# A change to a kernel

A Trainium2 kernel in Tile. Each change is traced through the code before it is run; then its result is given, and at the end why.

## The inputs

From the reference program:

~~~python
D_MODEL = 1024
BATCH = 1
SEQ = 512
DEPTH = 1
CTX_LEN = 256
GRID_W = 64
CHUNK = 64
EPS = 1e-6
GLA_HEADS = 4
GLA_DK = 64
GLA_DV = 128
GLA_INNER = GLA_HEADS * GLA_DV
GLA_RANK = 16
GLA_GATE_NORM = 16.0
SSD_HEADS = 8
SSD_P = 64
SSD_N = 64
SSD_GROUPS = 2
SSD_INNER = SSD_HEADS * SSD_P
SSD_CONV_DIM = SSD_INNER + 2 * SSD_GROUPS * SSD_N
CONV_K = 3
D_MIX = GLA_INNER + SSD_INNER
D_FF = -(-8 * D_MODEL // (3 * 256)) * 256
PROJ_SIZES = (GLA_HEADS * GLA_DK, GLA_HEADS * GLA_DK, GLA_INNER, GLA_INNER, 2 * GLA_RANK,
              SSD_INNER, SSD_CONV_DIM, 2 * SSD_HEADS)
D_IN_PROJ = sum(PROJ_SIZES)
PROJ_SPLITS = tuple(int(s) for s in np.cumsum(PROJ_SIZES)[:-1])
DEPTH_2 = 2
N_BRANCH = 4
BRANCH_WIDTH = 256
HEAD_DIM = 64
N_HEADS = BRANCH_WIDTH // HEAD_DIM
MLA_Q_RANK = 256
MLA_KV_RANK = 128
MLA_NOPE_DIM = 64
MLA_ROPE_DIM = 32
MLA_V_DIM = BRANCH_WIDTH // N_HEADS
ROPE_BASE = 10000.0
CONV_CH = BRANCH_WIDTH
CONV_WIDTH = 31
FORGET_BIAS_INIT = 3.0
TOP_K = 2
def setup_inputs(seed=0):
    out = dict(first_inputs(seed))
    for name, value in second_inputs(seed + 1).items():
        if name != "x":
            out[name + "_2"] = value
    return out
def setup_inputs(seed=0):
    import zlib
    import numpy as np
    out = dict(_drawn_inputs(seed))
    spreads = {}
    factors = {'conv_b': 4.02,
     'gla_bg_f': 2.769,
     'gla_bg_b': 2.969,
     'b_gate_2': 8.0,
     'b_forget_2': 56.232,
     'mla_q_norm_2': 8.0,
     'mla_kv_norm_2': 8.0,
     'conv_b_2': 6.546,
     'conv_ln_g_2': 7.291,
     'conv_ln_b_2': 8.0,
     'b_router_group_2': 4.623,
     'b_router_expert_2': 6.121}
    for name, (base, spread) in spreads.items():
        noise = np.random.default_rng([zlib.crc32(name.encode()), seed]).standard_normal(out[name].shape)
        drawn = base * np.exp(spread * noise) if base else spread * noise
        out[name] = jnp.asarray(drawn.astype(out[name].dtype))
    for name, factor in factors.items():
        out[name] = (out[name] * factor).astype(out[name].dtype)
    return out
~~~

## The kernel

This version passes the check below. Parts that the changes do not touch are left out, as marked.

~~~python
from contextlib import ExitStack, nullcontext
import numpy as np
import concourse.bass as bass
import concourse.tile as tile
from concourse import mybir
F32 = mybir.dt.float32
F32R = mybir.dt.float32r
BF = mybir.dt.bfloat16
I32 = mybir.dt.int32
AF = mybir.ActivationFunctionType
OP = mybir.AluOpType
AX = mybir.AxisListType.X
PSUM = bass.MemoryType.PSUM
DRAM = bass.MemoryType.DRAM
D = 1024
T = 512
TC = 256
TA = T + TC
NEG = -1.0e30
FF = 2816
NFT = FF // 128
# ... lines 22 to 27 stand in the diff
        self.parts = []
        self.n = 0
    def add(self, name, a):
        a = np.ascontiguousarray(a)
        self.at[name] = self.n
        self.parts.append(a)
        self.n += a.shape[-1]
def per_part(v):
    return np.asarray(v).reshape(-1, 128).T
def kpack(w):
    k, n = w.shape
# ... lines 39 to 41 left out
def pack(i):
    i = {k: np.asarray(v) for k, v in i.items()}
    a = {}
    a["x"] = i["x"].reshape(T, D)
    a["ctx"] = i["ctx"].reshape(TC, D)
    a["cT"] = np.ascontiguousarray(np.stack([per_part(i["c"][0]), per_part(i["c_ctx"])], axis=2))
    w = kpack(i["w_mod"][0]).reshape(128, 8, 24, 256).transpose(2, 0, 1, 3)
    a["wmod"] = np.ascontiguousarray(w).reshape(24, 128, 2048)
    wi = kpack(i["w_in"][0])
    q, k, v, r, lr, z, xbc, dt = np.split(wi, np.cumsum([256, 256, 512, 512, 32, 512, 768])[:7], axis=2)
    lrdt = np.concatenate([lr, dt], axis=2)
    units = [xbc[:, :, 0:256], xbc[:, :, 256:512], xbc[:, :, 512:768], lrdt, k, v[:, :, :256], v[:, :, 256:], q,
             r[:, :, :256], r[:, :, 256:], z[:, :, :256], z[:, :, 256:]]
    a["win"] = flat(units)
    wg = np.zeros((32, 512), np.float32)
# ... lines 57 to 64 left out
    wd = kpack(i["w_down"][0])
    a["wdn"] = flat([wd[:, 11 * s + k0:11 * s + k1, 512 * h:512 * h + 512]
                     for s in range(2) for h in range(2) for k0, k1 in ((0, 4), (4, 8), (8, 11))])
    C0, C1, C2 = consts()
    V = C1
# ... lines 70 to 79 left out
    V = C2
    for l in range(2):
        g = lambda n: i[n + "_2"][l]
        w = kpack(g("w_in"))
        cq, ckv, kr, sb, cv, fx, ff, gt = np.split(w, np.cumsum([256, 128, 32, 768, 512, 768, 4])[:7], axis=2)
        swp = lambda m: np.concatenate([m[..., 16:], m[..., :16]], axis=-1)
        units = [cq]
# ... lines 87 to 98 left out
        wb = [kpack(m) for m in g("w_branch")]
# ... lines 100 to 103 left out
        ge = np.concatenate([g("w_exp_gate").reshape(32, 8, 128, 256), g("w_exp_up").reshape(32, 8, 128, 256)], axis=3)
        a[f"weg{l}"] = np.ascontiguousarray(ge.transpose(0, 2, 1, 3)).reshape(32, 128, 4096)
        de = g("w_exp_down").reshape(32, 2, 128, 1024)
# ... lines 107 to 120 left out
    R = Cols()
# ... lines 122 to 131 left out
    a["rows"] = np.concatenate(R.parts)
    return a, (C0, C1, C2), R
def consts():
# ... lines 135 to 137 left out
    C0, C1, C2 = Cols(), Cols(), Cols()
    C0.add("ident", (r == c).astype(f))
    C0.add("ones", np.ones((128, 128), f))
    C0.add("mnb", np.where(r >= c, 0, NEG).astype(f))
    C1.add("trif", (r <= c).astype(f))
    C1.add("trib", (r >= c).astype(f))
    C1.add("mnf", np.where(r <= c, 0, NEG).astype(f))
    C1.add("mgl", ((r < c) + 2.0 * (r == c)).astype(f))
    s = np.zeros((128, 2), f)
    for g in range(4):
        s[32 * g, 0] = 1
        s[32 * g + 1, 1] = 1
    C1.add("sel", s)
    C1.add("selb", np.repeat(s[:, :1], 128, axis=1))
    C1.add("hm", np.stack([(p < 64), (p >= 64)], axis=1).astype(f))
# ... lines 153 to 159 stand in the diff
    C2.add("sgn", np.where(p % 32 < 16, -1.0, 1.0).reshape(128, 1).astype(f))
    return C0, C1, C2
class K:
    def __init__(self, tc, aps, out, C, R, dbg=None):
        self.tc, self.nc, self.i, self.out = tc, tc.nc, aps, out
        self.R, self.C, self.dbg = R, C, dbg
        self.ct = {}
        self.es = ExitStack()
        self.cst = self.es.enter_context(tc.tile_pool(name="cst", bufs=1))
        self.wraw = self.es.enter_context(tc.tile_pool(name="wraw", bufs=3))
        self.wsp = self.es.enter_context(tc.tile_pool(name="wsp", bufs=6))
        self.small = self.es.enter_context(tc.tile_pool(name="small", bufs=3))
        self.xp = self.es.enter_context(tc.tile_pool(name="xp", bufs=1, reuse_waits="tile"))
        self.consts(0, self.cst)
    def pair(self):
        return [self.xp.tile([128, 8, T], F32R, name=n) for n in ("xH", "xL")]
    def dump(self, name, ap):
        if self.dbg is not None and name in self.dbg:
            self.nc.gpsimd.dma_start(self.dbg[name], ap)
    def flat_ap(self, name, off, p, n):
        t = self.i[name]
        return bass.AP(tensor=t.tensor, offset=t.offset + off, ap=[[n, p], [1, n]])
    def load(self, name, off, n):
        R = self.wraw.tile([128, 2048], F32, name="R")
        self.last = self.nc.sync.dma_start(R[:, :n], self.flat_ap(name, off, 128, n))
        return R
    def row(self, name, off, n, p=128):
        t = self.i["rows"]
        return bass.AP(tensor=t.tensor, offset=t.offset + self.R.at[name] + off, ap=[[0, p], [1, n]])
# ... lines 189 to 196 left out
    def con(self, name, n=128):
        return self.vec(name, 0, n)
    def split(self, ap, n, lo=None):
        nc = self.nc
        H = self.wsp.tile([128, 512], F32R, name="H")
        L = self.wsp.tile([128, 512], F32R, name="L")
# ... lines 203 to 205 left out
    def mm3(self, out, aH, aL, bH, bL, first, last):
        mm = self.nc.tensor.matmul
        mm(out, aH, bH, start=first, stop=False)
        mm(out, aH, bL, start=False, stop=False)
        mm(out, aL, bH, start=False, stop=last)
    def held(self, R, kt, w, WH, WL, lo=None):
# ... lines 212 to 219 left out
    def halves(self, R, kt, w, lo=None):
        v = R[:, :kt * w].rearrange("p (k w) -> p k w", w=w)
        hk = 512 // w
        res = []
        for k0 in range(0, kt, hk):
            k1 = min(kt, k0 + hk)
            H, L = self.split(R[:, k0 * w:k1 * w], (k1 - k0) * w, lo and lo[k0 // hk])
            Hv, Lv = (t[:, :(k1 - k0) * w].rearrange("p (k w) -> p k w", w=w) for t in (H, L))
            res += [(Hv[:, k - k0], Lv[:, k - k0]) for k in range(k0, k1)]
        return res
    def o1(self, R, kt, w, cts, toks, alloc, evac, lo=None):
        self.o1_s(self.halves(R, kt, w, lo), kt, cts, toks, alloc, evac)
    def o1_s(self, ks, kt, cts, toks, alloc, evac):
        for ci, (c0, m) in enumerate(cts):
# ... lines 234 to 240 left out
    def o2a(self, R, kt, w, tts, alloc, evac, lo=None):
        self.o2a_s(self.halves(R, kt, w, lo), kt, tts, alloc, evac, 0, w)
    def o2a_s(self, ks, kt, tts, alloc, evac, c0, n):
        for (xH, xL), t, to in tts:
# ... lines 245 to 260 left out
        R = self.load(name, off, n * 512)
        for H, L in self.halves(R, n, 512):
# ... lines 263 to 269 left out
        for k, (H, L) in enumerate(ks, k0):
# ... lines 271 to 275 left out
        for _ in range(3):
# ... lines 277 to 282 left out
        for _ in range(3):
# ... lines 284 to 291 left out
        R = k.load("wmod", u * 128 * 2048, 2048)
        p = self.bank()
        Rv = R.rearrange("p (k w) -> p k w", w=256)
        for kt in range(8):
# ... lines 296 to 302 left out
        rows = []
# ... lines 304 to 334 left out
def block1_start(k):
    tc, nc = k.tc, k.nc
    V, A, G = nc.vector, nc.scalar, nc.gpsimd
    i = k.i
    xtp = k.xtp
    hH, hL = k.pair()
    cH = xtp.tile([128, 8, TC], F32R, name="cH")
    cL = xtp.tile([128, 8, TC], F32R, name="cL")
    with ExitStack() as es:
        P = lambda name, bufs, **kw: es.enter_context(tc.tile_pool(name=name, bufs=bufs, reuse_waits="tile", **kw))
        pp = P("pp", 2, space=PSUM)
        ps = P("ps", 2, space=PSUM)
        mp, m1 = P("mod", 2), P("mod1", 1)
# ... lines 348 to 357 left out
        def tokens(n):
            ts = ((0, 1), (2, 3), (4, 5), ())[n]
            for t in ts:
                nc.sync.dma_start(xin[t], (i["x"] if t < 4 else i["ctx"])[128 * (t % 4):128 * (t % 4) + 128])
            for t in ts:
                A.activation(junk, xin[t], AF.Square, accum_out=ss[:, t:t + 1])
            if ts:
                c = slice(ts[0], ts[1] + 1)
                V.tensor_scalar(ss[:, c], ss[:, c], 1.0 / D, 1e-6, op0=OP.mult, op1=OP.add)
                k.rsqrt(rst[:, c], ss[:, c], 2)
                A.activation(xin[ts[0]], xin[ts[0]], AF.Copy, scale=rst[:, ts[0]:ts[0] + 1])
                V.tensor_scalar(xin[ts[1]], xin[ts[1]], rst[:, ts[1]:ts[1] + 1], None, op0=OP.mult)
# ... lines 370 to 373 left out
        for kt in range(8):
            p = pp.tile([128, TA], F32, name="bk2", bufs=3)
            for t in range(6):
                nc.tensor.transpose(p[:, t * 128:t * 128 + 128], xin[t][:, kt * 128:kt * 128 + 128], k.con("ident"))
# ... lines 378 to 388 left out
def block1_mixer(k, hl, hc):
    tc, nc = k.tc, k.nc
    V, A, G = nc.vector, nc.scalar, nc.gpsimd
    mm = nc.tensor.matmul
    i = k.i
    ident = k.con("ident")
    with ExitStack() as es:
        P = lambda name, bufs, **kw: es.enter_context(tc.tile_pool(name=name, bufs=bufs, reuse_waits="tile", **kw))
# ... lines 397 to 401 left out
        off = 0
# ... lines 403 to 418 left out
        sm = lambda name, n=16: one.tile([128, 6, n], F32, name=name)
# ... lines 420 to 436 left out
            wg = ep.tile([32, 512], F32, name="wg")
# ... lines 438 to 443 left out
                xp = cvp.tile([128, 10, 66], F32, name="xp")
# ... lines 445 to 477 left out
                    q = pp.tile([128, TA], F32, name="tq", bufs=1)
# ... lines 479 to 571 left out
            rt = k.xtp.tile([128, 4, 512], F32, name="rt", tag="cH")
# ... lines 573 to 657 left out
        pv = rb()
# ... lines 659 to 663 left out
        rv = nc.values_load(fi[0:1, 0:1], min_val=0, max_val=8192)
        with tc.If(rv > 0):
            with tc.For_i(0, 128, 1) as it:
                ci = one.tile([128, 2, 2, 4], F32, name="ci")
# ... lines 668 to 695 left out
        k.xr = k.es.enter_context(tc.tile_pool(name="xrp", bufs=1, side="right", reuse_waits="tile")).tile([128, 4, D], F32, name="xr")
# ... lines 697 to 727 left out
            py = ps.tile([128, 512], F32, name="py", bufs=2)
# ... lines 729 to 802 left out
        for kt in range(8):
# ... lines 804 to 812 left out
                pw = [ps.tile([128, 512], F32, name="py", bufs=2), ps.tile([128, 512], F32, name="py", bufs=2),
                      md.bank(), ps.tile([128, 512], F32, name="psy")]
        off = k.o2b_part("wout", 0, 4, oH, oL, 0, pw, 0, 8)
    return oH, oL, pw, off
def block1_tail(k, oH, oL, pw, off):
    tc, nc = k.tc, k.nc
    V, A, G = nc.vector, nc.scalar, nc.gpsimd
    i = k.i
    xr = k.xr
    with ExitStack() as es:
        es.enter_context(k.mpool)
        P = lambda name, bufs, **kw: es.enter_context(tc.tile_pool(name=name, bufs=bufs, reuse_waits="tile", **kw))
        one, two = P("one", 1), P("two", 2)
        ident = k.con("ident")
# ... lines 827 to 829 left out
        def evac(half, first=True, last=True):
# ... lines 831 to 840 left out
            v, w, rs = (two.tile([128, 1], F32, name=n, bufs=4) for n in ("rv", "rw", "rr"))
# ... lines 842 to 852 left out
        off = k.o2b_part("wout", off, 4, oH, oL, 0, pw, 4, 8)
# ... lines 854 to 887 left out
        first = [k.load("wff", f * 128 * 2048, 2048) for f in range(2)]
        w0 = [k.xtp.tile([128, 8, 256], F32R, name=n) for n in ("cH", "cL")]
        first = [k.held(first[0], 8, 256, *w0), k.halves(first[1], 8, 256)]
# ... lines 891 to 900 left out
        off = 0
# ... lines 902 to 940 left out
        self.st = {}
# ... lines 942 to 945 left out
    def half(self, t, h):
        k = self.k
        if t not in self.st:
            self.st[t] = k.small.tile([128, 2, 6], F32, name="bst", bufs=4)
        k.nc.vector.bn_stats(self.st[t][:, h], k.xr[:, t, 512 * h:512 * h + 512])
    def finish(self, t):
        self.apply(t, *self.stats(t))
    def stats(self, t):
        k, nc = self.k, self.k.nc
        V, A, G = nc.vector, nc.scalar, nc.gpsimd
        small = lambda name, n=1: k.small.tile([128, n], F32, name=name, bufs=4)
        v, w, r, n = small("lnv"), small("lnw"), small("lnr"), small("lnn")
        st = self.st.pop(t)
# ... lines 959 to 976 left out
        V, A, G = nc.vector, nc.scalar, nc.gpsimd
# ... lines 978 to 985 left out
    V, A, G = nc.vector, nc.scalar, nc.gpsimd
# ... lines 987 to 990 left out
    for yd in k.yd:
# ... lines 992 to 995 left out
    G.dma_start(pi, bass.AP(tensor=t.tensor, offset=t.offset, ap=[[0, 128], [1, T]]))
# ... lines 997 to 999 left out
    V.tensor_scalar(n, n, 12582912.0, None, op0=OP.subtract)
# ... lines 1001 to 1006 left out
    lim = 3.1415925
# ... lines 1008 to 1011 left out
    V.tensor_scalar(n, a, float(np.pi), None, op0=OP.is_gt)
# ... lines 1013 to 1016 left out
    V.tensor_copy(k.oneb, k.con("ones"))
# ... lines 1018 to 1024 left out
        pv = p.rearrange("p (c t) -> p c t", c=4)
# ... lines 1026 to 1028 left out
def layer_mix(k, l):
    tc, nc = k.tc, k.nc
    V, A, G = nc.vector, nc.scalar, nc.gpsimd
    mm = nc.tensor.matmul
    i, xr = k.i, k.xr
    ident = k.con("ident")
    with ExitStack() as es:
        P = lambda name, bufs, **kw: es.enter_context(tc.tile_pool(name=name, bufs=bufs, reuse_waits="tile", **kw))
# ... lines 1037 to 1046 left out
        s1 = P("s1", 1)
        xH, xL = k.pair()
# ... lines 1049 to 1054 left out
        off = 0
# ... lines 1056 to 1073 left out
        gb = s1.tile([128, 2, 36], F32, name="gb")
# ... lines 1075 to 1088 left out
        hb = s1.tile([128, 32], F32, name="hb")
# ... lines 1090 to 1098 left out
        pick = s1.tile([128, 4], BF, name="pick")
# ... lines 1100 to 1115 left out
        for kt in range(8):
# ... lines 1117 to 1155 left out
        def qkv(v, lo=None):
# ... lines 1157 to 1172 left out
        A.activation(fa[fr], krf[fr], AF.Abs, bias=bfc)
        A.activation(fa[fr], fa[fr], AF.Exp, scale=-1.0)
        A.activation(fa[fr], fa[fr], AF.Ln, bias=1.0)
        V.tensor_scalar(fm[fr], krf[fr], bfc, 0.0, op0=OP.add, op1=OP.min)
        V.tensor_sub(fa[fr], fa[fr], fm[fr])
        G.memset(one[fr], 1.0)
        V.tensor_tensor_scan(fs[fr], one[fr], fa[fr], 0.0, op0=OP.mult, op1=OP.add)
# ... lines 1180 to 1185 left out
        R = k.load(f"mla{l}", 0, 1536)
        conv(8)
        qt, kt = k.big([4, 512]), k.big([4, 512])
# ... lines 1189 to 1232 left out
        pv = pbank()
# ... lines 1234 to 1240 left out
        pr = pbank()
# ... lines 1242 to 1342 left out
        for kt in range(8):
# ... lines 1344 to 1351 left out
        wt, rt = ptt(), ptt()
        wg = wt[:, :288].rearrange("p (k n) -> p k n", n=36)
# ... lines 1354 to 1358 left out
        def settle(t):
            pl = (pbank if t % 2 else obank)()
            for h in range(2):
# ... lines 1362 to 1364 left out
                xT = tgt()
# ... lines 1366 to 1385 left out
        for c in range(4):
            R = k.load(f"wo{l}", c * 128 * 2048, 2048)
            if c < 2:
                k.o2a(R, 8, 256, mt, bank, oev(c))
            elif c == 2:
                ks.append(k.held(R, 8, 256, k.big([8, 256], F32R), k.big([8, 256], F32R)))
            else:
                ks.append(k.halves(R, 8, 256))
        for t in range(4):
            for c in (2, 3):
                k.o2a_s(ks[c - 2], 8, mt[t:t + 1], bank, oev(c), 0, 256)
            if t:
                settle(t - 1)
        settle(3)
        k.dump(f"xm{l}", xr)
def layer_moe(k, l):
    tc, nc = k.tc, k.nc
    V, A, G = nc.vector, nc.scalar, nc.gpsimd
    mm = nc.tensor.matmul
# ... lines 1405 to 1439 stand in the diff
            V.scalar_tensor_tensor(oh, oh, -100.0, it[:, None, 0:n].to_broadcast([128, 4, n]), op0=OP.mult, op1=OP.add)
            mi = rt([4], "mi")
            V.tensor_reduce(mi, oh, axis=AX, op=OP.min)
            V.tensor_tensor(oh, oh, mi[:, :, None].to_broadcast([128, 4, n]), op=OP.is_equal)
        bc = lambda a, n: a[:, :, None].to_broadcast([128, 4, n])
        og, gm = rt([4, 4], "og"), rt([4], "gm")
# ... lines 1446 to 1452 stand in the diff
        m1, m2 = rt([4], "m1"), rt([4], "m2")
        M = [rt([4, 32], "M0"), rt([4, 32], "M1")]
        first(se, 32, M[0], m1)
        V.scalar_tensor_tensor(se, M[0], 2 * NEG, se, op0=OP.mult, op1=OP.add)
# ... lines 1457 to 1632 stand in the diff
        def combine(ST, y, ln=None):
            for t in range(4):
                for h in range(2):
                    p = gb()
                    for b in range(2):
                        mm(p, ST[:, 128 * t:128 * t + 128], y[:, b, h], start=b == 0, stop=b == 1)
                    x = xr[:, t, 512 * h:512 * h + 512]
                    if ln is None:
                        V.tensor_add(x, x, p)
                    else:
                        V.scalar_tensor_tensor(x, x, 0.0, p, op0=OP.add, op1=OP.add, accum_out=ln.sums(t, h))
                if ln:
# ... lines 1645 to 1662 stand in the diff
                n = nc.sync.dma_start(ya[:, j], yd[T * j + 128 * t:T * j + 128 * t + 128])
                for put in puts:
# ... lines 1665 to 1747 stand in the diff
def body(tc, aps, out, C, R, dbg=None):
    k = K(tc, aps, out, C, R, dbg)
    nc = k.nc
    with k.es:
        dp = k.es.enter_context(tc.tile_pool(name="dp", bufs=1, space=DRAM))
        k.xd = [dp.tile([T, D], F32, name=f"xd{l}") for l in range(2)]
        k.yd = [dp.tile([2 * T, D], F32, name=f"yd{l}") for l in range(2)]
        if aps.get("x1") is None:
            with tc.tile_pool(name="xtp", bufs=1) as k.xtp, tc.tile_pool(name="c1", bufs=1) as k.c1p:
# ... lines 1757 to 1759 left out
        else:
            k.xr = k.es.enter_context(tc.tile_pool(name="xrp", bufs=1, side="right", reuse_waits="tile")).tile([128, 4, D], F32, name="xr")
            nc.sync.dma_start(k.xr, aps["x1"].rearrange("(t p) d -> p t d", p=128))
        k.c2 = k.es.enter_context(tc.tile_pool(name="c2", bufs=1, reuse_waits="tile"))
        k.consts(2, k.c2)
        k.cos, k.sin = (k.c2.tile([128, T], F32, name=n) for n in ("cos", "sin"))
        k.strib, k.oneb = (k.c2.tile([128, 128], BF, name=n) for n in ("strib", "oneb"))
        bp = k.es.enter_context(tc.tile_pool(name="big", bufs=8, reuse_waits="tile"))
        k.big = lambda shape, dt=F32: bp.tile([128] + shape, dt, name="B", tag="B")
# ... lines 1769 to 1774 left out
    arrays, C, R = pack(inputs)
# ... lines 1776 to 1785 left out
~~~

## The check

Each version is built for the chip and then run in the instruction-level simulator with its race detector on. The run must end, and the outputs must be finite and agree with the reference within bounds. A version can fail by a data race, a semaphore race, a deadlock, NaN or inf, wrong values, a read of memory that it has not written, or a refusal by the build. The simulator fills memory that was never written with NaN and refuses most reads of bytes that still belong to an earlier tile. Tile gives a tile its slot at its first write; tiles of one tag take their slots in the order in which the code first writes them, while other ready work may be reordered; a deadlock over slots is found when the kernel is built.

## Change 1, to the kernel above

~~~diff
--- before.py
+++ after.py
@@ -22,6 +22,8 @@
 ORDER = (2, 0, 1, 3)
 ALPHA = 4.0 ** 0.25
 NP = (1, 1, 0, 0)
+NS = 4
+CAP = 96
 class Cols:
     def __init__(self):
         self.at = {}
@@ -153,7 +155,7 @@
     C2.add("strict", np.where(r > c, 0, NEG).astype(f))
     C2.add("stri", (r < c).astype(f))
     C2.add("iota", np.broadcast_to(np.arange(256), (128, 256)).astype(f))
-    C2.add("pid", r.astype(f))
+    C2.add("pid1", (r + 1).astype(f))
     C2.add("bnd", np.broadcast_to(128.0 * np.arange(9), (128, 9)).astype(f))
     inv = f(10000.0) ** (-np.arange(16, dtype=f) / f(16))
     C2.add("invf", inv[p % 16].reshape(128, 1).astype(f))
@@ -1405,35 +1407,53 @@
     i, xr = k.i, k.xr
     ident = k.con("ident")
     xd, yd = k.xd[l], k.yd[l]
-    units = 0
-    order = [(p, p + 16 * a) for p in range(16) for a in range(2)]
-    def raw(src, spare=False):
-        nonlocal units
-        n = units % 11
-        if spare:
-            n = 8
+    weg, wed = i[f"weg{l}"], i[f"wed{l}"]
+    ND = 32 - NS
+    NP2 = ND // 2
+    NB = NS + NP2
+    loads = 0
+    def bring(dst, src):
+        with tc.issue_after(k.last.ins) if loads < NS else nullcontext():
+            nc.sync.dma_start(dst, src)
+    def load(e):
+        nonlocal loads
+        if isinstance(e, int):
+            g, d = weg[e], wed[e]
         else:
-            units += 1
-        R = k.big([2048]) if n < 8 else k.wraw.tile([128, 2048], F32, name="R")
-        with tc.issue_after(k.last.ins) if units < 12 else nullcontext():
-            nc.sync.dma_start(R, src)
-        return R
+            de = bass.ds(e, 1)
+            g, d = weg[de].rearrange("o p n -> (o p) n"), wed[de].rearrange("o p n -> (o p) n")
+        n = loads % 5
+        if n < 3:
+            up = [k.big([4, 512]) for u in range(2)]
+        else:
+            t = k.xp.tile([128, 2, 4, 512], F32, name="XW", tag=("xH", "xL")[n - 3])
+            up = [t[:, u] for u in range(2)]
+        dn = k.big([4, 512]) if n > 2 else k.wraw.tile([128, 4, 512], F32, name="R")
+        for u in range(2):
+            bring(up[u], g[:, 2048 * u:2048 * u + 2048])
+        bring(dn, d)
+        loads += 1
+        return up, dn
     with ExitStack() as es:
         P = lambda name, bufs, **kw: es.enter_context(tc.tile_pool(name=name, bufs=bufs, reuse_waits="tile", **kw))
         s1 = P("m1", 1)
         pp = P("mps", 1, space=PSUM)
-        gb = lambda: pp.tile([128, 512], F32, name="gb", bufs=3)
-        db = lambda: pp.tile([128, 512], F32, name="db", bufs=4)
+        gb = lambda: pp.tile([128, 512], F32, name="gb", bufs=2)
+        db = lambda: pp.tile([128, 512], F32, name="db", bufs=3)
+        xb = lambda: pp.tile([128, 512], F32, name="xb", bufs=2)
         hb = lambda: pp.tile([128, 512], F32, name="hb")
-        XS = [k.xp.tile([128, 4, 2 * T], F32, name=f"XS{n}", tag=t) for n, t in enumerate(("xH", "xL"))]
+        half = lambda shape, tag, name, dt=F32: k.wsp.tile([128] + shape, dt, name=name, tag=tag)
         L = k.logits
         for t in range(4):
             nc.scalar.dma_start(xd[128 * t:128 * t + 128], xr[:, t])
         rt = lambda shape, name: s1.tile([128] + shape, F32, name=name)
         ep = P("ep", 2)
-        e0 = [ep.tile([128, 8, 128], F32R, name=n) for n in ("eH", "eL")]
+        xg = [rt([D], f"xg{n}") for n in range(3)]
+        for x in xg:
+            G.memset(x, 0.0)
         k.dump(f"L{l}", L)
         it = k.con("iota", 256)
+        W = [load(e) for e in range(2)]
         def first(vals, n, oh, mx):
             V.reduce_max(mx, vals, axis=AX)
             V.tensor_tensor(oh, vals, mx[:, :, None].to_broadcast([128, 4, n]), op=OP.is_ge)
@@ -1446,7 +1466,7 @@
         first(L[:, :, 0:4], 4, og, gm)
         gn = rt([4, 4], "gn")
         V.tensor_scalar(gn, og, -NEG, NEG, op0=OP.mult, op1=OP.add)
-        se = ep.tile([128, 4, 32], F32, name="se", tag="es")
+        se = rt([4, 32], "se")
         Mb = s1.tile([128, 4, 32], BF, name="Mb")
         V.tensor_tensor(se.rearrange("p t (g e) -> p t g e", e=8), L[:, :, 4:36].rearrange("p t (g e) -> p t g e", e=8),
                         gn[:, :, :, None].to_broadcast([128, 4, 4, 8]), op=OP.add)
@@ -1457,176 +1477,155 @@
         first(se, 32, M[1], m2)
         V.tensor_add(Mb, M[0], M[1])
         p = gb()
+        for t in range(4):
+            mm(p[:, 128:160], k.oneb, Mb[:, t], start=t == 0, stop=t == 3)
         mm(p[:, 0:128], k.strib, Mb.rearrange("p t e -> p (t e)"), start=True, stop=False)
         for t in range(3):
             mm(p[:, 32 * t + 32:128], k.oneb, Mb[:, t:t + 1].to_broadcast([128, 3 - t, 32]), start=False, stop=t == 2)
-        for t in range(4):
-            mm(p[:, 128:160], k.oneb, Mb[:, t], start=t == 0, stop=t == 3)
-        cnt, st, sw = rt([16, 2], "cnt"), rt([16, 2], "st"), rt([16], "sw")
-        wi = s1.tile([128, 16], I32, name="wi")
-        V.tensor_copy(cnt, p[:, 128:160].rearrange("p (a b) -> p b a", b=16))
-        cf, sf = (x.rearrange("p b a -> p (b a)") for x in (cnt, st))
-        V.tensor_tensor_scan(sf, k.con("ones", 32), cf, 0.0, op0=OP.mult, op1=OP.add)
-        V.tensor_sub(sf, sf, cf)
-        sp = st[:, :, 0]
-        rk, sj, wx = ([rt([4], f"{n}{j}") for j in range(2)] for n in ("rk", "sj", "wx"))
-        pos = rt([2, 4], "pos")
-        tm = [ep.tile([128, 4, 32], F32, name="tm", tag="hH") for j in range(2)]
-        v4 = lambda x: x.rearrange("p t (a b) -> p t a b", b=16)
-        pv = p[:, 0:128].rearrange("p (t a b) -> p t a b", a=2, b=16)
+        d = slice(NS, 32)
+        cnt, key, rank, sm = (rt([32], n) for n in ("cnt", "key", "rank", "sm"))
+        base, lim, blk = (rt([32], n) for n in ("base", "lim", "blk"))
+        V.tensor_copy(cnt, p[:, 128:160])
+        V.scalar_tensor_tensor(key, cnt, -32.0, it[:, 0:32], op0=OP.mult, op1=OP.add)
+        gt = rt([ND, ND], "gt")
+        V.tensor_tensor(gt, key[:, None, d].to_broadcast([128, ND, ND]), key[:, d, None].to_broadcast([128, ND, ND]), op=OP.is_lt)
+        G.memset(base[:, 0:NS], 0.0)
+        G.memset(lim[:, 0:NS], 128.0)
+        V.reduce_sum(rank[:, d], gt, axis=AX)
+        V.tensor_scalar(sm[:, d], rank[:, d], float(NP2), None, op0=OP.is_ge)
+        V.tensor_scalar(base[:, d], sm[:, d], float(CAP), None, op0=OP.mult)
+        V.tensor_scalar(lim[:, d], sm[:, d], float(128 - CAP), float(CAP), op0=OP.mult, op1=OP.add)
+        off, rhs = rt([4, 32], "off"), [rt([4, 64], "rhs0"), rt([4, 64], "rhs1")]
+        wx = [rt([4], "wx0"), rt([4], "wx1")]
+        all4 = lambda a: a[:, None, :].to_broadcast([128, 4, 32])
+        tm = [half([4, 32], "L", "tm") for j in range(2)]
+        V.tensor_tensor(off, p[:, 0:128].rearrange("p (t e) -> p t e", e=32), all4(base), op=OP.add)
+        V.tensor_tensor(se, off, all4(lim), op=OP.is_ge)
+        V.scalar_tensor_tensor(se, se, 1000.0, off, op0=OP.mult, op1=OP.add)
         for j in range(2):
+            V.tensor_tensor(tm[j], se, M[j], op=OP.mult)
+            V.reduce_sum(wx[j], tm[j], axis=AX)
+        tid = rt([4], "tid")
+        V.tensor_scalar(tid, it[:, 0:4], 128.0, k.con("pid1", 1), op0=OP.mult, op1=OP.add)
+        for j in range(2):
+            V.tensor_tensor(rhs[j][:, :, 0:32], M[j], bc(tid, 32), op=OP.mult)
             if j == 0:
-                V.tensor_tensor(v4(se), pv, st.rearrange("p b a -> p a b")[:, None].to_broadcast([128, 4, 2, 16]), op=OP.add)
-            V.tensor_tensor(tm[j], se, M[j], op=OP.mult)
-            V.reduce_sum(pos[:, j], tm[j], axis=AX)
-        tid = rt([4], "tid")
-        V.tensor_scalar(tid, it[:, 0:4], 128.0, k.con("pid", 1), op0=OP.mult, op1=OP.add)
-        p8 = pos.rearrange("p j t -> p (j t)")
-        ge, bl, sl = rt([8, 9], "ge"), s1.tile([128, 2, 4, 16], BF, name="bl"), rt([8], "sl")
-        V.tensor_tensor(ge, p8[:, :, None].to_broadcast([128, 8, 9]), k.con("bnd", 9)[:, None, :].to_broadcast([128, 8, 9]), op=OP.is_ge)
-        V.reduce_sum(sl, ge[:, :, 1:9], axis=AX)
-        V.scalar_tensor_tensor(sl, sl, -128.0, p8, op0=OP.mult, op1=OP.add)
-        V.tensor_sub(ge[:, :, 0:8], ge[:, :, 0:8], ge[:, :, 1:9])
+                V.tensor_scalar(tid, tid, float(T), None, op0=OP.add)
+        V.tensor_sub(m2, m2, m1)
+        A.activation(m2, m2, AF.Exp)
+        V.tensor_tensor(gn, L[:, :, 0:4], bc(gm, 4), op=OP.subtract)
+        A.activation(gn, gn, AF.Exp)
+        gp, wk = rt([4], "gp"), rt([4], "wk")
+        V.reduce_sum(gp, gn, axis=AX)
+        V.tensor_scalar(m1, m2, 1.0, None, op0=OP.add)
+        V.tensor_mul(m1, m1, gp)
+        V.reciprocal(wk, m1)
         for j in range(2):
-            V.tensor_scalar(bl[:, j, :, 0:8], ge[:, 4 * j:4 * j + 4, 0:8], k.con("pid", 1), None, op0=OP.mult)
-            V.tensor_tensor(bl[:, j, :, 8:16], ge[:, 4 * j:4 * j + 4, 0:8], bc(it[:, 0:4], 8), op=OP.mult)
-        q = hb()
-        for j in range(2):
-            R = ep.tile([128, 4, 128], BF, name="Rx", tag="ey")
-            for t in range(4):
-                n = 4 * j + t
-                V.tensor_scalar(R[:, t], it[:, 0:128], sl[:, n:n + 1], None, op0=OP.is_equal)
-                mm(q[:, 0:16], R[:, t], bl[:, j, t], start=n == 0, stop=n == 7)
-        xi, xf = s1.tile([128, 8], I32, name="xi"), rt([16], "xf")
-        V.tensor_copy(xf, q[:, 0:16])
-        known = V.scalar_tensor_tensor(xi, xf[:, 8:16], 128.0, xf[:, 0:8], op0=OP.mult, op1=OP.add)
-        for b in range(8):
-            x = ep.tile([128, D], F32, name="xg", tag=("ey", "eH", "eL")[b % 3])
-            G.indirect_dma_start(out=x, out_offset=None, in_=xd, in_offset=bass.IndirectOffsetOnAxis(ap=xi[:, b:b + 1], axis=0),
-                                 bounds_check=T - 1, oob_is_err=False)
-            for h in range(2):
-                p = db()
-                for c in range(4):
-                    kt = 4 * h + c
-                    nc.tensor.transpose(p[:, 128 * c:128 * c + 128], x[:, 128 * kt:128 * kt + 128], ident)
-                (A.copy if h else V.tensor_copy)(XS[h][:, :, 128 * b:128 * b + 128], p.rearrange("p (c t) -> p c t", c=4))
-        with tc.issue_after(known.ins):
-            for j in range(2):
-                V.tensor_tensor(v4(tm[j]), sp[:, None, None].to_broadcast([128, 4, 2, 16]), v4(M[j]), op=OP.mult)
-                V.reduce_sum(sj[j], tm[j], axis=AX)
-                V.tensor_sub(rk[j], pos[:, j], sj[j])
-        def window():
-            V.tensor_scalar(sw, sp, 2.0 * T - 128, None, op0=OP.min)
-            V.tensor_copy(wi, sw)
-        window()
-        wsj = rt([4], "wsj")
-        bad = rt([4], "bad")
-        def places():
-            for j in range(2):
-                V.tensor_scalar(wsj, sj[j], 2.0 * T - 128, None, op0=OP.min)
-                V.tensor_sub(wx[j], pos[:, j], wsj)
-                V.tensor_scalar(bad, rk[j], 0.0, None, op0=OP.is_lt)
-                V.scalar_tensor_tensor(bad, rk[j], 128.0, bad, op0=OP.is_ge, op1=OP.add)
-                V.scalar_tensor_tensor(wx[j], bad, 1000.0, wx[j], op0=OP.mult, op1=OP.add)
-        with tc.issue_after(known.ins):
-            V.tensor_scalar(tid, tid, 1.0, None, op0=OP.add)
-            V.tensor_sub(m2, m2, m1)
-            A.activation(m2, m2, AF.Exp)
-            V.tensor_tensor(gn, L[:, :, 0:4], bc(gm, 4), op=OP.subtract)
-            A.activation(gn, gn, AF.Exp)
-            gp = rt([4], "gp")
-            V.reduce_sum(gp, gn, axis=AX)
-            V.tensor_scalar(m1, m2, 1.0, None, op0=OP.add)
-            V.tensor_mul(m1, m1, gp)
-            wk = rt([4], "wk")
-            V.reciprocal(wk, m1)
-            rhs = [rt([4, 48], "rhs0"), rt([4, 48], "rhs1")]
-            for j in range(2):
-                V.tensor_tensor(rhs[j][:, :, 0:16], M[j][:, :, 0:16], M[j][:, :, 16:32], op=OP.add)
-                V.tensor_tensor(rhs[j][:, :, 0:16], rhs[j][:, :, 0:16], bc(tid, 16), op=OP.mult)
-                V.tensor_tensor(rhs[j][:, :, 16:48], M[j], bc(wk, 32), op=OP.mult)
-                if j == 0:
-                    V.tensor_scalar(tid, tid, float(T), None, op0=OP.add)
-                    V.tensor_mul(wk, wk, m2)
-        ix = s1.tile([128, 16], I32, name="ix")
-        tk = [rt([16], "tk0"), rt([16], "tk1")]
-        ws, z = rt([32], "ws"), rt([16], "z")
+            V.tensor_tensor(rhs[j][:, :, 32:64], M[j], bc(wk, 32), op=OP.mult)
+            if j == 0:
+                V.tensor_mul(wk, wk, m2)
         def table():
             q = hb()
             for n in range(8):
                 j, t = n // 4, n % 4
-                R = ep.tile([128, 128], F32, name="Rt", tag="hL")
+                R = half([128], "L", "Rt")
                 V.tensor_scalar(R, it[:, 0:128], wx[j][:, t:t + 1], None, op0=OP.is_equal)
-                mm(q[:, :48], R, rhs[j][:, t], start=n == 0, stop=n == 7)
+                mm(q[:, :64], R, rhs[j][:, t], start=n == 0, stop=n == 7)
             return q
-        def tokens(t, z, t0, t1):
+        def tokens(t, z, t0, t1, put, get):
             V.tensor_scalar(z, t, 0.0, 99999.0, op0=OP.is_equal, op1=OP.mult)
             V.scalar_tensor_tensor(t0, t, -1.0, z, op0=OP.add, op1=OP.add)
-            if t1 is tk[1]:
-                V.tensor_copy(ix, t0)
             V.tensor_scalar(z, t0, float(T), -float(T), op0=OP.is_ge, op1=OP.mult)
+            if put is not None:
+                V.tensor_copy(put, t0)
             V.tensor_add(t0, t0, z)
+            V.tensor_copy(get, t0)
             V.tensor_scalar(t1, t0, -256.0, None, op0=OP.add)
-        places()
         q = table()
-        V.tensor_copy(ws, q[:, 16:48])
-        tokens(q[:, 0:16], z, *tk)
-        k.dump(f"ws{l}", ws)
-        pn, ex, cx, bn = rt([16], "pn"), rt([16], "ex"), rt([16], "cx"), rt([16, 7], "bn")
+        V.tensor_scalar(blk[:, d], rank[:, d], -2.0, float(ND - 1), op0=OP.mult, op1=OP.add)
+        V.tensor_mul(blk[:, d], blk[:, d], sm[:, d])
+        V.tensor_add(blk[:, d], blk[:, d], rank[:, d])
+        wide = lambda a: a[:, None, :].to_broadcast([128, NP2, ND])
+        PD, tmp = rt([NP2, ND], "PD"), gt.rearrange("p a b -> p (a b)")[:, :NP2 * ND].rearrange("p (a b) -> p a b", b=ND)
+        V.tensor_tensor(PD, wide(blk[:, d]), it[:, 0:NP2, None].to_broadcast([128, NP2, ND]), op=OP.is_equal)
+        tq, tw, tz, t1 = (rt([NB], n) for n in ("tq", "tw", "tz", "t1"))
+        t0 = rt([NB], "t0")
+        V.tensor_copy(tq[:, 0:NS], q[:, 0:NS])
+        V.tensor_tensor(tmp, PD, wide(q[:, NS:32]), op=OP.mult)
+        V.reduce_sum(tq[:, NS:NB], tmp, axis=AX)
+        ix, xi = s1.tile([128, NB], I32, name="ix"), s1.tile([128, NB], I32, name="xi")
+        tokens(tq, tz, t0, t1, ix, xi)
+        def gather(x, idx):
+            G.indirect_dma_start(out=x, out_offset=None, in_=xd, in_offset=bass.IndirectOffsetOnAxis(ap=idx, axis=0),
+                                 bounds_check=T - 1, oob_is_err=False)
+        for b in range(3):
+            gather(xg[b], xi[:, b:b + 1])
+        V.tensor_copy(tw[:, 0:NS], q[:, 32:32 + NS])
+        V.tensor_tensor(tmp, PD, wide(q[:, 32 + NS:64]), op=OP.mult)
+        V.reduce_sum(tw[:, NS:NB], tmp, axis=AX)
+        who, ids = rt([2, ND], "who"), rt([NP2, 2], "ids")
+        idi = s1.tile([128, NP2, 2], I32, name="idi")
+        V.tensor_tensor(who[:, 1], it[:, d], sm[:, d], op=OP.mult)
+        V.tensor_tensor(who[:, 0], it[:, d], who[:, 1], op=OP.subtract)
+        for j in range(2):
+            V.tensor_tensor(tmp, PD, wide(who[:, j]), op=OP.mult)
+            V.reduce_sum(ids[:, :, j], tmp, axis=AX)
+        V.tensor_copy(idi, ids)
+        bn, ex, cx, cap = half([32, 4], "L", "bn"), rt([32], "ex"), rt([32], "cx"), rt([32], "cap")
         nx = s1.tile([128, 1], I32, name="nx")
-        V.tensor_add(pn, cnt[:, :, 0], cnt[:, :, 1])
-        V.tensor_tensor(bn, pn[:, :, None].to_broadcast([128, 16, 7]), k.con("bnd", 9)[:, None, 1:8].to_broadcast([128, 16, 7]), op=OP.is_gt)
+        V.tensor_tensor(cap, lim, base, op=OP.subtract)
+        V.tensor_tensor(key, cnt, cap, op=OP.subtract)
+        V.tensor_tensor(bn, key[:, :, None].to_broadcast([128, 32, 4]), k.con("bnd", 4)[:, None, :].to_broadcast([128, 32, 4]), op=OP.is_gt)
         V.reduce_sum(ex, bn, axis=AX)
-        V.tensor_tensor_scan(cx, k.con("ones", 16), ex, 0.0, op0=OP.mult, op1=OP.add)
-        V.tensor_copy(nx, cx[:, 15:16])
-        def at(ap):
-            E = mybir.EngineType
-            v = nc.values_load(ap, engines=(E.Activation, E.DVE, E.Pool), min_val=0, max_val=2 * T - 128,
-                               skip_runtime_bounds_check_because="bounded by the minimum taken above")
-            return bass.ds(v, 128)
-        def rows(w, e0=None):
-            eH, eL = e0 or [ep.tile([128, 8, 128], F32R, name=n) for n in ("eH", "eL")]
+        V.tensor_tensor_scan(cx, k.con("ones", 32), ex, 0.0, op0=OP.mult, op1=OP.add)
+        V.tensor_copy(nx, cx[:, 31:32])
+        def turned(x):
+            res = []
             for h in range(2):
-                s = slice(4 * h, 4 * h + 4)
-                A.copy(eH[:, s], XS[h][:, :, w])
-                (G if h else V).tensor_sub(eL[:, s], XS[h][:, :, w], eH[:, s])
-            return eH, eL
-        def up(wg, eH, eL, w, s, lo=(V, G, V, V)):
+                p = xb()
+                for c in range(4):
+                    s = slice(512 * h + 128 * c, 512 * h + 128 * c + 128)
+                    nc.tensor.transpose(p[:, 128 * c:128 * c + 128], x[:, s], ident)
+                xT = half([4, 128], "H", "xT")
+                (A.copy if h else V.tensor_copy)(xT, p.rearrange("p (c t) -> p c t", c=4))
+                res.append(xT)
+            return res
+        def spans(ws):
+            if len(ws) == 1:
+                return [(slice(0, 128), ws[0])]
+            return [(slice(0, 64), ws[0]), (slice(64, CAP), ws[0]), (slice(CAP, 128), ws[1])]
+        def up(ws, xT, w, s):
             pgu = gb()
-            for u in range(2):
-                for j, (H, L) in enumerate(k.halves(wg[u], 4, 512, (V, V, G, V) if u else lo)):
-                    kt = 4 * u + j
-                    k.mm3(pgu, eH[:, kt], eL[:, kt], H, L, kt == 0, kt == 7)
-            k.gone = A.activation(s, pgu[:, 0:256], AF.Silu)
-            V.scalar_tensor_tensor(s, s, w, pgu[:, 256:512], op0=OP.mult, op1=OP.mult)
+            for kt in range(8):
+                for r, (wu, _) in spans(ws):
+                    mm(pgu[r], xT[kt // 4][:, kt % 4, r], wu[kt // 4][:, kt % 4], start=kt == 0, stop=kt == 7)
+            A.activation(s, pgu[:, 0:256], AF.Silu)
+            k.gone = V.scalar_tensor_tensor(s, s, w, pgu[:, 256:512], op0=OP.mult, op1=OP.mult)
             return s
-        def down(h, wd, pd, first, last):
+        def down(ws, h, pd):
             p = hb()
             for c in range(2):
                 nc.tensor.transpose(p[:, 128 * c:128 * c + 128], h[:, 128 * c:128 * c + 128], ident)
-            hH = ep.tile([128, 2, 128], F32R, name="hH")
-            hL = ep.tile([128, 2, 128], F32R, name="hL")
-            pv = p[:, :256].rearrange("p (c t) -> p c t", c=2)
-            A.copy(hH, pv)
-            V.tensor_sub(hL, pv, hH)
-            for n, (H, L) in enumerate(k.halves(wd, 4, 512, (V, G, V, V))):
-                c = n % 2
-                k.mm3(pd[n // 2], hH[:, c], hL[:, c], H, L, first and c == 0, last and c == 1)
-        def scatter(pd, p):
+            hT = half([2, 128], "L", "hT")
+            A.copy(hT, p[:, :256].rearrange("p (c t) -> p c t", c=2))
+            for n in range(2):
+                for c in range(2):
+                    for r, (_, wd) in spans(ws):
+                        mm(pd[n][r], hT[:, c, r], wd[:, 2 * n + c], start=c == 0, stop=c == 1)
+        puts = []
+        def scatter(pd, b):
             y = ep.tile([128, D], F32, name="ey")
             A.copy(y[:, :512], pd[0])
             V.tensor_copy(y[:, 512:], pd[1])
-            n = G.indirect_dma_start(out=yd, out_offset=bass.IndirectOffsetOnAxis(ap=ix[:, p:p + 1], axis=0), in_=y,
+            n = G.indirect_dma_start(out=yd, out_offset=bass.IndirectOffsetOnAxis(ap=ix[:, b:b + 1], axis=0), in_=y,
                                      in_offset=None, bounds_check=2 * T - 1, oob_is_err=False)
             tc.declare_no_dep(n.ins, group=f"rows{l}", reason="distinct rows")
             tc.add_to_no_dep_group(f"rows{l}", n.ins)
             puts.append(n.ins.name)
-        def keep(pd, t0, t1, pool, tag):
-            y = k.big([2, 2, 512], F32R)
+        def keep(pd, t0, t1, y, ST):
             for h in range(2):
                 A.copy(y[:, 0, h], pd[h])
                 V.tensor_sub(y[:, 1, h], pd[h], y[:, 0, h])
-            ST = pool.tile([128, 512], F32R, name="ST", tag=tag)
             V.tensor_scalar(ST[:, 0:256], it, t0, None, op0=OP.is_equal)
             V.tensor_scalar(ST[:, 256:512], it, t1, None, op0=OP.is_equal)
             return ST, y
@@ -1645,18 +1644,6 @@
                     ln.finish(t)
                     if l == 1:
                         nc.sync.dma_start(k.out[128 * t:128 * t + 128], xr[:, t])
-        weg, wed = i[f"weg{l}"], i[f"wed{l}"]
-        puts = []
-        def load(e):
-            return [raw(weg[e][:, 2048 * u:2048 * u + 2048]) for u in range(2)] + [raw(wed[e])]
-        def finish(n, h, wd):
-            nonlocal pd
-            p, e = order[n]
-            if n % 2 == 0:
-                pd = [db(), db()]
-            down(h, wd, pd, n % 2 == 0, n % 2 == 1)
-            if n % 2 and n < 31:
-                scatter(pd, p)
         def readback(t):
             ya = k.big([2, D])
             for j in range(2):
@@ -1665,83 +1652,92 @@
                     tc.add_manual_dep(n.ins, put, mybir.DependencyInfo(mybir.DependencyClass.Sync, mybir.DependencyReason.DATA),
                                       reason="rows of every expert")
             return ya
-        later = pd = None
-        W = load(0)
-        for n, (p, e) in enumerate(order):
-            w, W = W, load(order[n + 1][1]) if n < 31 else None
-            if n == 30:
+        def who_is(ap):
+            return nc.values_load(ap, engines=(mybir.EngineType.SP,), min_val=0, max_val=31,
+                                  skip_runtime_bounds_check_because="an expert's number")
+        def weights(b):
+            if b < NS:
+                return [W[b] if b < 2 else load(b)]
+            return [load(who_is(idi[0:1, b - NS, j:j + 1])) for j in range(2)]
+        later, xT = None, [turned(xg[0])]
+        ws = weights(0)
+        for b in range(NB):
+            nxt = weights(b + 1) if b + 1 < NB else None
+            if b == NB - 1:
                 lgb = k.big([2, D])
                 nc.sync.dma_start(lgb[:, 0], k.row(f"ln2_g{l}", 0, D))
                 nc.sync.dma_start(lgb[:, 1], k.row(f"ln2_b{l}", 0, D))
-            if n == 0:
-                xe = rows(slice(0, 128), e0)
-            elif n % 2 == 0:
-                xe = rows(at(wi[0:1, p:p + 1]))
-            h = up(w[:2], *xe, ws[:, e:e + 1], ep.tile([128, 256], F32, name="es"), (V, G, V, V) if n else (G, G, G, G))
+            if b + 3 < NB:
+                gather(xg[b % 3], xi[:, b + 3:b + 4])
+            h = up(ws, xT.pop(), tw[:, b:b + 1], rt([256], "el") if b == NB - 1 else half([256], "L", "es"))
             if later:
-                finish(*later)
-            later = n, h, w[2]
-            if n == 30:
-                back = [readback(t) for t in range(4)]
-            if 4 <= n < 8:
+                pd = [db(), db()]
+                down(later[1], later[0], pd)
+                scatter(pd, b - 1)
+            if b + 1 < NB:
+                xT.append(turned(xg[(b + 1) % 3]))
+            later = h, ws
+            ws = nxt
+            if 2 <= b < 6:
                 with tc.issue_after(k.gone.ins):
-                    A.activation(xr[:, n - 4], xr[:, n - 4], AF.Copy, scale=ALPHA)
-        rv = nc.values_load(nx[0:1, 0:1], min_val=0, max_val=7)
+                    V.tensor_scalar(xr[:, b - 2], xr[:, b - 2], ALPHA, None, op0=OP.mult)
+        back = [readback(t) for t in range(4)]
+        rv = nc.values_load(nx[0:1, 0:1], min_val=0, max_val=40)
         with tc.If(rv > 0):
-            turn, oh, o2, c1 = rt([1], "turn"), rt([16], "oh"), rt([16], "o2"), rt([6], "c1")
-            ci = s1.tile([128, 2], I32, name="ci")
+            turn, oh, o2, c1 = rt([1], "turn"), rt([32], "oh"), rt([32], "o2"), rt([8], "c1")
+            ci, gi = s1.tile([128, 1], I32, name="ci"), s1.tile([128, 1], I32, name="gi")
+            bad, in_ = rt([4], "bad"), [rt([4], "in0"), rt([4], "in1")]
             V.tensor_scalar(turn, ex[:, 0:1], 0.0, None, op0=OP.mult)
+            V.tensor_tensor(off, off, all4(base), op=OP.subtract)
             def pick(o, a):
                 V.tensor_tensor(o2, oh, a, op=OP.mult)
                 V.reduce_sum(o, o2, axis=AX)
             with tc.For_i(0, rv, 1):
-                pr, b0, r0, r1 = (c1[:, n:n + 1] for n in range(4))
+                pr, r0, r1, tk, wa, t0_, t1_, zz = (c1[:, n:n + 1] for n in range(8))
                 V.tensor_scalar(oh, cx, turn, None, op0=OP.is_le)
                 V.reduce_sum(pr, oh, axis=AX)
-                pick(r0, ex)
+                V.tensor_scalar(oh, it[:, 0:32], pr, None, op0=OP.is_equal)
+                V.tensor_tensor(o2, cx, ex, op=OP.subtract)
+                V.tensor_tensor(o2, o2, oh, op=OP.mult)
+                V.reduce_sum(r0, o2, axis=AX)
                 V.tensor_sub(r0, turn, r0)
-                V.tensor_scalar(r0, r0, 128.0, 128.0, op0=OP.mult, op1=OP.add)
-                V.tensor_scalar(oh, it[:, 0:16], pr, None, op0=OP.is_equal)
-                pick(b0, sp)
-                pick(r1, pn)
-                V.tensor_add(r1, r1, b0)
-                V.tensor_add(r0, r0, b0)
-                V.tensor_scalar(b0, r0, 2.0 * T - 128, None, op0=OP.min)
-                V.tensor_copy(ci[:, 0:1], pr)
-                V.tensor_copy(ci[:, 1:2], b0)
+                pick(r1, cap)
+                V.scalar_tensor_tensor(r0, r0, 128.0, r1, op0=OP.mult, op1=OP.add)
+                V.tensor_copy(ci, pr)
                 V.tensor_scalar(turn, turn, 1.0, None, op0=OP.add)
                 for j in range(2):
-                    V.tensor_scalar(bad, pos[:, j], r0, 0.0, op0=OP.subtract, op1=OP.is_lt)
-                    V.tensor_scalar(rk[j], pos[:, j], r0, 128.0, op0=OP.subtract, op1=OP.is_ge)
-                    V.tensor_add(bad, bad, rk[j])
-                    V.tensor_scalar(rk[j], pos[:, j], r1, None, op0=OP.is_ge)
-                    V.tensor_add(bad, bad, rk[j])
-                    V.tensor_scalar(wx[j], pos[:, j], b0, None, op0=OP.subtract)
-                    V.scalar_tensor_tensor(wx[j], bad, 1000.0, wx[j], op0=OP.mult, op1=OP.add)
+                    V.tensor_tensor(se, M[j], all4(oh), op=OP.mult)
+                    V.reduce_sum(in_[j], se, axis=AX)
+                    V.tensor_tensor(se, se, off, op=OP.mult)
+                    V.reduce_sum(wx[j], se, axis=AX)
+                    V.tensor_scalar(wx[j], wx[j], r0, None, op0=OP.subtract)
+                    V.tensor_scalar(bad, wx[j], 0.0, None, op0=OP.is_lt)
+                    V.tensor_sub(bad, bad, in_[j])
+                    V.tensor_scalar(bad, bad, 1.0, 1000.0, op0=OP.add, op1=OP.mult)
+                    V.tensor_add(wx[j], wx[j], bad)
                 q = table()
-                tk1, wa, wb, t0, t1, zz = (rt([1], f"v{n}") for n in range(6))
-                for n, o in enumerate((tk1, wa, wb)):
-                    pick(o, q[:, 16 * n:16 * n + 16])
-                tokens(tk1, zz, t0, t1)
-                pe = nc.values_load(ci[0:1, 0:1], engines=(mybir.EngineType.SP,), min_val=0, max_val=15,
-                                    skip_runtime_bounds_check_because="a pair's number")
-                xe = rows(at(ci[0:1, 1:2]))
-                pe2 = None
-                pd2 = None
-                for a in range(2):
-                    de = bass.ds(pe + 16 * a, 1)
-                    wg = [raw(weg[de, :, 2048 * u:2048 * u + 2048].rearrange("o p n -> (o p) n"), True) for u in range(2)]
-                    wd = raw(wed[de].rearrange("o p n -> (o p) n"), True)
-                    h = up(wg, *xe, (wa, wb)[a], k.wsp.tile([128, 512], F32, name="hx", tag="L")[:, :256])
-                    if a == 0:
-                        pd2 = [gb(), gb()]
-                    down(h, wd, pd2, a == 0, a == 1)
-                combine(*keep(pd2, t0, t1, k.wsp, "H"))
+                pick(tk, q[:, 0:32])
+                pick(wa, q[:, 32:64])
+                tokens(tk, zz, t0_, t1_, None, gi)
+                gather(xg[0], gi)
+                pe = bass.ds(who_is(ci[0:1, 0:1]), 1)
+                g, dn = weg[pe].rearrange("o p n -> (o p) n"), wed[pe].rearrange("o p n -> (o p) n")
+                wu = []
+                for u in range(2):
+                    wu.append(k.big([4, 512]))
+                    nc.sync.dma_start(wu[u], g[:, 2048 * u:2048 * u + 2048])
+                wd = k.wraw.tile([128, 4, 512], F32, name="R")
+                nc.sync.dma_start(wd, dn)
+                h = up([(wu, wd)], turned(xg[0]), wa, half([256], "L", "es"))
+                pd2 = [db(), db()]
+                down([(wu, wd)], h, pd2)
+                combine(*keep(pd2, t0_, t1_, k.big([2, 2, 512], F32R), half([512], "H", "ST", F32R)))
         for t in range(4):
             for j in range(2):
                 (G if j else V).tensor_add(xr[:, t], xr[:, t], back[t][:, j])
-        finish(*later)
-        kept = keep(pd, tk[0][:, 15:16], tk[1][:, 15:16], ep, "ey")
+        pd = [db(), db()]
+        down(later[1], later[0], pd)
+        kept = keep(pd, t0[:, NB - 1:NB], t1[:, NB - 1:NB], k.big([2, 2, 512], F32R), half([512], "H", "ST", F32R))
         ln = LN(k, [lgb[:, 0, :512], lgb[:, 0, 512:]], [lgb[:, 1, :512], lgb[:, 1, 512:]], (1, 1, 1, 1), k.wsp.tile([128, 512], F32, name="ljunk", tag="H"))
         combine(*kept, ln)
         k.dump(f"xo{l}", xr)
~~~

### Trace

1. Hunks in order.
- New constants `NS = 4`, `CAP = 96`; `pid` becomes `pid1` (r+1).
- `raw` becomes `bring`/`load`, taking weights into tags B, xH/xL (`XW`) and R. PSUM is gb 2, db 3, xb 2, hb 1. New are `half` tiles in `wsp` (tags H, L), `xg0..2` with memset, and an early `W`. `XS` and `e0` go.
- `se` moves to `s1`.
- The count matmuls move ahead of the prefix matmuls in one bank. New routing tiles (rank, base, lim, blk, PD, idi). Direct gathers. `spans` splits partitions into 0:64, 64:96, 96:128. fp32 matmuls replace `mm3`. `keep` takes its tiles from the caller.
- The old `load` and `finish` go.
- The main loop runs over NB blocks with register-indexed weights; the overflow loop is rewritten; the last block goes through `keep`.

2. Sizes. ND = 28, NP2 = 14, NB = 18. PSUM takes 2+3+2+1 = 8 banks, which fits. `XW` is 2·4·512·4 = 16384 B, equal to the xH slot of 8·512·4. Pool m1 grows by `xg` (12288 B), `gt` (3136), `PD` (1568), `el` (1024), `se` and `off` (1024) and a wider `rhs` (512). Pool ep loses eH and eL (16 KiB at two buffers each) and es, hH, hL. Net growth is small, and parts of the other pools are left out, so no total can be formed.

3. Bank `p`. Do the two groups clear each other? The count group (columns 128:160) now finishes first. The prefix matmul with `start=True` then clears the bank's bits and writes 0:128. The Trainium skill, "PSUM — Partial Sum Buffer", states that this clears bits and not data, so `cnt` still reads valid counts. The later prefix matmuls add on columns 32:128, whose bits are set. Sound.

4. Groups in `up`. For b ≥ 4, kt = 0 issues three `start=True` matmuls into `pgu[0:64]`, `pgu[64:96]` and `pgu[96:128]`. The same page gives the zero region as the bank times the quadrants written, and treats different quadrants as independent. Here the quadrants are {0,1}, {2} and {3}, which are disjoint. `down` uses the same split. All outputs start at 0, 64 or 96, and each lhsT starts at partition 0, so these are column tiles of one row tile. The Trainium skill, "TensorE: Matmul & The Clock Gate", lists 0/32/64/96 as column positions.

5. Routing values. `key = -32·cnt + e` is unique, and `rank` counts smaller keys, so rank 0 is the busiest expert. Ranks 14..27 get base 96 and lim 128; the others get base 0 and lim 96. `blk` is rank for rank < 14 and rank + 27 − 2·rank = 27 − rank otherwise, so ranks 0 and 27 share block 0, and 13 and 14 share block 13. Tokens past `lim` get +1000 and miss the one-hot in `table`. Paired experts occupy rows 0..95 and 96..127, so the `PD` sum never mixes two tokens. `ids[:, :, 0]` is the large expert and `ids[:, :, 1]` the small one, matching `ws[0]` and `ws[1]`. `tmp` takes 392 of the 784 elements of `gt`, after `rank` has read it. An empty row gives t0 = 99998, then 99486, which is out of bounds and skipped. Such a row of `xg` keeps the memset zero or an earlier finite row, and has weight 0.

6. `wsp` slots (6 each). Tag L holds `tm`×2, eight `Rt`, `bn`, `es` and `hT`. Each is read soon after its write, and `es` lives one trip. Tag H holds two `xT` per trip. No cycle arises here.

7. Weight slots. Loads 0..3 are the static experts; block b ≥ 4 uses loads 2b−4 and 2b−3. With n = load % 5: n = 0,1,2 takes two B and one R; n = 3 takes xH and one B; n = 4 takes xL and one B. A cycle of five loads uses 8 B, 3 R, one xH and one xL. Load 8 (xH) waits on `up` of block 3, load 9 (xL) on block 4, and load 13 on block 6. Each is an earlier block. `down` of block b−1 runs after `up` of block b, so the R tiles are the tight case:
- `up(7)` needs loads 10 and 11 (up parts).
- In code order dn10 precedes up11. It needs an R slot, the previous holders being dn5 (block 4), dn6 and dn7 (block 5).
- dn10 takes dn5's slot, freed by `down(4)` in trip 5. dn11 waits on `down(5)` in trip 6, and dn12 likewise. All precede the consumer.
- `up(8)` needs up12 and up13; dn12 stands between them and needs only `down(5)`.
No load waits on a block later than its own consumer.

8. End of the loop. Load 28 takes 1 B, 29 takes 1 B, 30 and 31 take 2 B each plus R. `lgb` is 1 B. After the loop the long-lived B tiles are `lgb` and four `back`, which makes 5. Up30 and up31 are freed by `up(17)`, and dn28 and dn29 by `down(16)`, both inside the loop. Inside the If, `wu` takes two and `y` one, a total of 8, exactly the pool. R holds dn30 and dn31 across the If, and `wd` takes the third slot, freed by dn27. After the If, `y` finds free slots. Block 17's `h` is `el` in `s1`, so it survives.

9. db has three banks for pairs. The next `pd[1]` waits for the previous `pd[0]` copy in `scatter`, which depends on nothing later. In the If, `pd2` holds two db banks while `combine` uses gb, and `q` (hb) is fully picked before `down` reallocates hb.

10. `xg` reuse. `gather(xg[b % 3], …)` in trip b follows `turned(xg[b % 3])` from trip b−1 in code order, on the same tile, so the write follows the read. `turned(xg[(b+1) % 3])` reads the gather of trip b−2, or the initial one.

11. `yd`. Scatters cover blocks 0..16. Block 17 and the overflow rows come through `keep`, so their `yd` rows stay unwritten here, and they rely on the loop `for yd in k.yd:`, whose body is left out. `readback` now follows the loop, when all 17 `puts` exist, and has a manual dependency on each.

12. Overflow loop. `off − base` restores the rank within the expert. r0 = cap + 128·(turn − (cx − ex)). A token outside expert `pr` has `in_` = 0 and gets +1000. A token below r0 has bad = 1 − 1 + 1, also +1000, and with r0 ≤ 512 it stays above 127. Rows of 128 or more miss the iota. `rv` stays below 40, since 1024 assignments give under 8 + 32 turns.

13. New operands. `bring` and the If's loads copy a 2-D source `[128, 2048]` into a 3-D `[128, 4, 512]` destination, where the old code used equal shapes. Bytes and order agree; whether the builder demands equal shapes, the Trainium skill does not say. There are 28 `who_is` loads on SP, and their register use is likewise not covered. Each PSUM-reading vector op has one PSUM input. `keep` writes `ST` and `y` as F32R, as before.

14. Weighing. No printed line gives a certain fault. The riskiest new access is the three interleaved groups in `pgu`, closed by `spans` placing them at 0, 64 and `CAP` = 96 on disjoint quadrants. The remaining risk is a build refusal over DMA shapes, registers, or the exactly full B pool. The forecast is a pass.

Verdict before the run: it passes the check (chance of passing: 57 in 100).

### Result

The version passed the check. It also gave the right result on a Trainium2 chip.

## Why change 1 passed

A near version deadlocked:

~~~text
DeadlockException: Deadlock detected!
Tile Rt_12864 (needed by I-12809, BassTileConditionalBlock from kernel.py::1686) is waiting for a slot of tag 'L' of pool 'wsp' (bufs=6); only 1 of that tag's slots is held (by es_12730), but this control-flow block can't start until as many are free as its body uses.
If the tiles on a line above must be live at the same time, raise bufs= for their tag or give some of them another tag.
  line 1778, in kernel: with tile.TileContext(nc, schedule_with_timeline_sim=True) as tc:
~~~

From that version to this one:

~~~diff
--- before.py
+++ after.py
@@ -1670,5 +1670,5 @@
             if b + 3 < NB:
                 gather(xg[b % 3], xi[:, b + 3:b + 4])
-            h = up(ws, xT.pop(), tw[:, b:b + 1], half([256], "L", "es"))
+            h = up(ws, xT.pop(), tw[:, b:b + 1], rt([256], "el") if b == NB - 1 else half([256], "L", "es"))
             if later:
                 pd = [db(), db()]
~~~

The tightest place is the slot count at `with tc.If(rv > 0):`. The deciding rule comes from the message: the block starts only when as many slots of a tag are free as its body uses.

The body writes ten tag L tiles: eight `Rt`, `es` and `hT`. `wsp` has `bufs=6`. The near version fails with five slots free and this one builds, so the body likely claims all six.

The last block's `h` is written before the If and read only after it, in `down(later[1], later[0], pd)`. In the near version it was `half([256], "L", "es")`, likely the message's `es_12730`. It held one L slot until after the block, while `Rt_12864` in the block waited for slots, so neither could proceed.

The line `rt([256], "el") if b == NB - 1` puts that tile in `s1` and leaves tag L empty at entry. Earlier `es` tiles are safe because the next trip's `down` reads them inside the loop.

Two other tags, which do hold tiles across the block, fit exactly. In B, `lgb` and four `back` are held and the body uses three, 8 of 8. In R, the last block's two `dn` tiles are held and `wd` is added, 3 of 3.

The trace in hindsight. Step 8 came closest: it counted B and R across the If and noted `el`, but only as surviving, without counting the body's tag L use. Step 14 ranked `pgu` riskiest; the near run points to slots at the If.

Step 12 is false in "has `in_` = 0 and gets +1000": `wx` is −r0, below zero, so bad = 1 − 0 + 1 and 2000 is added, still missing the iota. Step 13's "28 `who_is` loads" omits the one in the If, making 29. Step 2's "Net growth is small" is also off: the `m1` additions it lists come to 19552 B, while `ep` loses 22528 B with `eH`, `eL`, `es`, `hH` and `hL`, so those tiles shrink the total.

Step 11 rested on the left-out `yd` loop. The result settles the doubts over DMA shapes, registers, space and the full B pool for this build.

To carry over. When a tile is written before a `tc.If` and read after it, count per tag the slots held across the block plus those its body uses, against `bufs`. If the body cycles through a whole tag, put the carried tile in another tag or pool.
